# A change to a kernel

A Trainium2 kernel in Tile. Each change is traced through the code before it is run; then its result is given, and at the end why.

## The inputs

From the reference program:

~~~python
D_MODEL = 1024
BATCH = 1
SEQ = 2048
DEPTH = 1
HEAD_DIM = 64
ATT_HEADS = 8
ATT_KV_HEADS = 2
ATT_GROUP = ATT_HEADS // ATT_KV_HEADS
ATT_WIDTH = ATT_HEADS * HEAD_DIM
KV_WIDTH = ATT_KV_HEADS * HEAD_DIM
WINDOW = 128
BLOCK = 128
RWKV_HEADS = 8
RWKV_WIDTH = RWKV_HEADS * HEAD_DIM
DECAY_LORA = 64
AAA_LORA = 64
MV_LORA = 32
GATE_LORA = 128
MIX_WIDTH = ATT_WIDTH + RWKV_WIDTH
ATT_IN = ATT_WIDTH + 2 * KV_WIDTH
RWKV_IN_SIZES = (RWKV_WIDTH, RWKV_WIDTH, RWKV_WIDTH, DECAY_LORA, AAA_LORA, GATE_LORA)
SHIFT_WIDTH = sum(RWKV_IN_SIZES)
IN_WIDTH = ATT_IN + SHIFT_WIDTH
D_FF = 2816
CONV_WIDTH = 3
RMS_EPS = 1e-5
LNX_EPS = 64e-5
NEG_INF = -1e30
kernel_name = "hymba_swa_sink_alibi_rwkv7_convglu"
_first_inputs = setup_inputs
_narrow_inputs = setup_inputs
~~~

The reference program's inputs, by name, type and shape:

~~~text
x: float32 [1, 2048, 1024]
norm1_g: float32 [1, 1024]
w_in: float32 [1, 1024, 2560]
attn_sinks: float32 [1, 8]
shift_mu: float32 [1, 1792]
w0: float32 [1, 512]
w2: float32 [1, 64, 512]
a0: float32 [1, 512]
a2: float32 [1, 64, 512]
g2: float32 [1, 128, 512]
k_k: float32 [1, 512]
k_a: float32 [1, 512]
r_k: float32 [1, 512]
lnx_g: float32 [1, 512]
lnx_b: float32 [1, 512]
v0: float32 [0, 512]
v1: float32 [0, 512, 32]
v2: float32 [0, 32, 512]
w_out: float32 [1, 1024, 1024]
norm2_g: float32 [1, 1024]
ffn_w_gate: float32 [1, 1024, 2816]
ffn_w_up: float32 [1, 1024, 2816]
conv_w: float32 [1, 3, 2816]
conv_b: float32 [1, 2816]
ffn_w_down: float32 [1, 2816, 1024]
final_g: float32 [1024]
~~~

## The kernel

This version passes the check below. Parts that the changes do not touch are left out, as marked.

~~~python
import math
from contextlib import ExitStack
import concourse.bass as bass
import concourse.tile as tile
from concourse import mybir
from concourse.bass import ds
from concourse.masks import make_identity
from concourse._compat import with_exitstack
F32 = mybir.dt.float32
F32R = mybir.dt.float32r
AF = mybir.ActivationFunctionType
ALU = mybir.AluOpType
# ... lines 13 to 15 left out
P = 128
T = 2048
D = 1024
NK = D // P
BLK = 512
# ... lines 21 to 37 left out
def hybrid_trunk_kernel(
    ctx: ExitStack,
    tc: tile.TileContext,
    x, norm1_g, w_in, attn_sinks, shift_mu, w0, w2, a0, a2, g2, k_k, k_a, r_k,
    lnx_g, lnx_b, w_out, norm2_g, ffn_w_gate, ffn_w_up, conv_w, conv_b, ffn_w_down,
    final_g, out,
):
# ... lines 45 to 56 left out
    def tr_(**kw):
        in_order("pe", nc.tensor.transpose(**kw))
    def act(*args, **kw):
        in_order("act", nc.scalar.activation(*args, **kw))
# ... lines 61 to 79 left out
    gtt = gordered("tensor_tensor")
    gts = gordered("tensor_scalar")
    gcopy = gordered("tensor_copy")
    gmemset = gordered("memset")
    gsel = gordered("affine_select")
    giota = gordered("iota")
    tt = ordered("tensor_tensor")
    stt = ordered("scalar_tensor_tensor")
    tsc = ordered("tensor_scalar")
    vcopy = ordered("tensor_copy")
    recip = ordered("reciprocal")
    scan = ordered("tensor_tensor_scan")
    ttr = ordered("tensor_tensor_reduce")
    vred = ordered("tensor_reduce")
    vtrans = ordered("transpose")
    def f32(ap):
        return ap.bitcast(F32)
    cpool = ctx.enter_context(tc.tile_pool(name="consts", bufs=1))
    dpool = ctx.enter_context(tc.tile_pool(name="dram", bufs=1, space=DRAM))
    ddpool = ctx.enter_context(tc.tile_pool(name="dram2", bufs=3, space=DRAM))
    catT = dpool.tile([2 * RW, T], F32, name="catT")
    x2d = dpool.tile([T, D], F32, name="x2d")
    hTd = dpool.tile([P, NK, T], F32, name="hTd")
    ident = cpool.tile([P, P], F32, name="ident")
    make_identity(nc, ident)
    mhalf = cpool.tile([P, 8], F32, name="mhalf")
    nc.vector.memset(mhalf, -0.5)
    def dma(**kw):
        i = nc.sync.dma_start(**kw)
        if order.get("prologue", True):
            in_order("sp", i)
    xf = x[0]
    x_t = xf.rearrange("(n p) d -> n p d", p=P)
    cat3 = catT.rearrange("(k p) t -> p k t", p=P)
    w_in3 = w_in[0].rearrange("(k p) c -> p k c", p=P)
    out_t = out[0].rearrange("(n p) d -> n p d", p=P)
    x2_t = x2d.rearrange("(n p) d -> n p d", p=P)
    def rms_scale(pool, xt, sq, name):
        ms = pool.tile([P, 1], F32, tag="ms", name=f"ms_{name}", bufs=4)
        act(sq, xt, AF.Square, scale=1.0 / 32.0, accum_out=ms)
        rs = pool.tile([P, 1], F32, tag="rs", name=f"rs_{name}", bufs=4)
        gts(out=ms, in0=ms, scalar1=RMS_EPS, scalar2=None, op0=ALU.add)
        gtt(out=rs, in0=ms, in1=mhalf[:, 0:1], op=ALU.pow)
        return rs
    def mm3(ps, passes, first=True, last=True):
        n = len(passes)
        for i, (lh, ll, rh, rl) in enumerate(passes):
            mm(out=ps, lhsT=lh, rhs=rh, start=first and i == 0, stop=False)
            mm(out=ps, lhsT=lh, rhs=rl, start=False, stop=False)
            mm(out=ps, lhsT=ll, rhs=rh, start=False, stop=last and i == n - 1)
    with ExitStack() as A:
        acon = A.enter_context(tc.tile_pool(name="acon", bufs=1))
        hp = A.enter_context(tc.tile_pool(name="hp", bufs=1))
        wp = A.enter_context(tc.tile_pool(name="wp", bufs=2))
        sp = A.enter_context(tc.tile_pool(name="sp", bufs=2))
        tp = A.enter_context(tc.tile_pool(name="tp", bufs=1))
        pp = A.enter_context(tc.tile_pool(name="pp", bufs=2))
        ap_ = A.enter_context(tc.tile_pool(name="attn", bufs=1))
        ps_mm = A.enter_context(tc.tile_pool(name="ps_mm", bufs=2, space=PSUM))
        ps_pre = A.enter_context(tc.tile_pool(name="ps_pre", bufs=2, space=PSUM))
        ps_at = A.enter_context(tc.tile_pool(name="ps_at", bufs=2, space=PSUM))
        ps_ch = A.enter_context(tc.tile_pool(name="ps_ch", bufs=1, space=PSUM))
        xs0 = []
        for i in range(2):
            t_ = pp.tile([P, NCH, 2, P], F32, tag="W", name=f"x_{i}").rearrange("p c s t -> p (c s t)")
            xs0 += [t_[:, :D], t_[:, D:]]
        def tmp512(name, dt=F32, n=BLK):
            return tp.tile([P, n], dt, tag="t", name=name, bufs=3)
        def fin512(name):
            return tp.tile([P, BLK], F32, tag="f", name=name, bufs=2)
        def pre(name):
# ... lines 151 to 187 stand in the diff
        ones2 = acon.tile([P, 2], F32, name="ones2")
        onesb = acon.tile([P, P], F32, name="onesb")
        cent = acon.tile([P, P], F32, name="cent")
        rmask = acon.tile([P, NCH, C], mybir.dt.bfloat16, name="rmask")
        cmask = acon.tile([P, 2, C], F32, name="cmask")
        cmb = cmask.rearrange("p s t -> p (s t)").unsqueeze(1)
        qsc = acon.tile([P, 4], F32, name="qsc")
        bias = acon.tile([P, 256], F32, name="bias")
        kTh = acon.tile([P, 5, P], F32R, name="kTh")
        kTl = acon.tile([P, 5, P], F32R, name="kTl")
        vth = acon.tile([P, 5, P], F32R, name="vth")
        vtl = acon.tile([P, 5, P], F32R, name="vtl")
        NE = 3
        Es = [acon.tile([P, NCH, C + 1], F32, name=f"E{i}") for i in range(NE)]
# ... lines 202 to 211 stand in the diff
            ts_(out=w0h, in0=w0h, scalar1=0.5, scalar2=None, op0=ALU.mult)
            ts_(out=a0h, in0=a0h, scalar1=0.5, scalar2=None, op0=ALU.mult)
            ts_(out=nkk, in0=kk_, scalar1=-1.0, scalar2=None, op0=ALU.mult)
            ts_(out=hka, in0=ka_, scalar1=0.5, scalar2=None, op0=ALU.mult)
            ts_(out=oka, in0=ka_, scalar1=-0.5, scalar2=1.0, op0=ALU.mult, op1=ALU.add)
        def mixer_consts():
            nc.vector.memset(ones2, 0.0)
            nc.vector.memset(ones2[0:64, 0:1], 1.0)
            nc.vector.memset(ones2[64:128, 1:2], 1.0)
            nc.vector.memset(onesb, 0.0)
            nc.vector.memset(onesb[0:64, 0:64], 1.0)
            nc.vector.memset(onesb[64:128, 64:128], 1.0)
            stt(out=cent, in0=onesb, scalar=-1.0 / HD, in1=ident, op0=ALU.mult, op1=ALU.add)
            nc.vector.memset(rmask, 1.0)
            nc.vector.memset(rmask[:, :, 0:1], 0.0)
            nc.vector.memset(cmask, 1.0)
            for r in (0, 64):
                for s in (0, 1):
                    gsel(out=cmask[r:r + 64, s, :], in_=cmask[r:r + 64, s, :], pattern=[[1, C]],
                                            compare_op=ALU.is_gt if s == 0 else ALU.is_ge, fill=0.0, base=0,
                                            channel_multiplier=-1)
            for e in Es:
                nc.vector.memset(e[:, :, 0:1], 1.0)
            for t_ in TTs:
                gmemset(t_, 0.0)
            for s_ in state:
                nc.vector.memset(s_, 0.0)
            disti = tmp512("disti", mybir.dt.int32, 256)
            giota(disti, pattern=[[1, 256]], base=-128, channel_multiplier=-1)
            vcopy(out=bias, in_=disti)
            gsel(out=bias, in_=bias, pattern=[[-1, 256]], compare_op=ALU.is_ge,
                                    fill=NEG * 256.0, base=128, channel_multiplier=1)
            gsel(out=bias, in_=bias, pattern=[[1, 256]], compare_op=ALU.is_gt,
                                    fill=NEG * 256.0, base=0, channel_multiplier=-1)
            for j in range(4):
                nc.vector.memset(qsc[0:64, j:j + 1], 0.125 * 2.0 ** (j + 1))
                nc.vector.memset(qsc[64:128, j:j + 1], 0.125 * 2.0 ** (j + 5))
        def rcols(i):
            return [w_in3[:, :, ATT_IN + i * P:ATT_IN + (i + 1) * P]]
        tiles = [["wa", "k0", "r0", "gd", "v0"], ["k1", "r1", "v1", "ak", "av"], ["q0", "k2", "r2", "v2", "q1"],
                 ["k3", "r3", "v3", "q2", "q3"]]
        def wcols(nm):
            if nm in ("wa", "gd"):
                return rcols(12 if nm == "wa" else 13)
            if nm in ("ak", "av"):
                return [w_in3[:, :, 512:640] if nm == "ak" else w_in3[:, :, 640:768]]
            j = int(nm[1])
            if nm[0] == "q":
                return [w_in3[:, :, 64 * j:64 * j + 64], w_in3[:, :, 256 + 64 * j:320 + 64 * j]]
            return rcols({"r": 0, "k": 4, "v": 8}[nm[0]] + j)
        wseq = [(f"{nm}_{b}", wcols(nm)) for b in range(NBLK) for ph in tiles for nm in ph]
        wo_src = [w_out[0, 256 * m:256 * m + 256].rearrange("(k p) d -> p k d", p=P) for m in range(4)]
        wseq += [(f"wo{m}", wo_src[m]) for m in range(1, 4)]
        wseq += [(f"c{i}", [cat3[:, :, i * P:(i + 1) * P]]) for i in range(NOA)]
        wready = []
        wstage = []
        def w_dma():
            if not wseq:
                return
            name, srcs = wseq.pop(0)
            w32 = wp.tile([P, NK, P], F32, tag="w32", name=f"w32_{name}", bufs=2)
            o = 0
            if name[:2] == "wo":
                dma(out=w32.rearrange("p (k a) c -> p k (a c)", k=2), in_=srcs[:, :, 0:BLK])
                srcs = []
            for s in srcs:
                n = s.shape[-1]
                dma(out=w32[:, :, o:o + n], in_=s)
                o += n
            wstage.append((name, w32))
        def w_split(half):
            if wstage and wstage[0][0][:2] == "wo":
                return
            if half == 0:
# ... lines 286 to 288 left out
                wready.append((name, wp.tile([P, NK, P], F32R, tag="wh", name=f"wh_{name}"),
                               wp.tile([P, NK, P], F32R, tag="wl", name=f"wl_{name}")))
# ... lines 291 to 295 left out
            act(wh[:, ks], w32[:, ks], AF.Copy)
            gtt(out=wl[:, ks], in0=w32[:, ks], in1=f32(wh[:, ks]), op=ALU.subtract)
# ... lines 298 to 302 left out
        def defer(us, fn, key=None):
            clk["n"] += 1
            todo.append((clk["t"] + us, clk["n"], fn, key))
# ... lines 306 to 315 left out
        def t_in_proj(F, b, name, done):
            box = {}
            def piece(k):
                def go():
                    if k == 0:
                        nm, box["h"], box["l"] = wready.pop(0)
                        assert nm == f"{name}_{b}", (nm, name, b)
# ... lines 323 to 328 left out
                        box["ps"] = ps_mm.tile([P, BLK], F32, tag="mm", name=f"pin_{name}_{b}")
                    hh, hl = H[b]
                    for kk in (k, k + 1):
                        mm3(box["ps"], [(box["h"][:, kk], box["l"][:, kk], hh[kk], hl[kk])], first=kk == 0, last=kk == NK - 1)
                    if k == NK - 2:
                        done(box["ps"])
                return go
            for k in range(0, NK, 2):
                F.append((1.3, piece(k)))
        def wo_load():
            H["wo"] = sp.tile([P, D], F32, tag="x", name="wo_0", bufs=1)
            dma(out=H["wo"].rearrange("p (k c) -> p k c", k=2), in_=wo_src[0][:, :, 0:BLK])
        def wo_block():
            h_tiles(NBLK)
            def go(m):
# ... lines 344 to 348 left out
                for k in range(2):
                    hh, hl = (t_[2 * m + k] for t_ in H[NBLK])
                    act(hh, v[:, k], AF.Copy)
                    f = tt if k else gtt
                    f(out=hl, in0=v[:, k], in1=f32(hh), op=ALU.subtract)
# ... lines 354 to 360 left out
        def t_oproj(F, i):
            box = {}
            def piece(k):
                def go():
                    if k == 0:
                        need(f"h_{NBLK}")
                        nm, box["h"], box["l"] = wready.pop(0)
                        assert nm == f"c{i}"
                        w_split(0)
                        box["ps"] = ps_mm.tile([P, BLK], F32, tag="mm", name=f"poa_{i}")
                        box["x"] = tmp512(f"xr_{i}")
                        dma(out=box["x"], in_=x_t[i][:, 0:BLK])
# ... lines 373 to 375 left out
                    for kk in (k, k + 1):
                        mm3(box["ps"], [(box["h"][:, kk], box["l"][:, kk], wh_[kk], wl_[kk])], first=kk == 0, last=kk == NK - 1)
                    if k == NK - 2:
                        tt(out=box["x"], in0=box["ps"], in1=box["x"], op=ALU.add)
                        dma(out=x2_t[i][:, 0:BLK], in_=box["x"])
                return go
            for k in range(0, NK, 2):
                F.append((1.3, piece(k)))
        def shift_into(b, i, dst, name, then=None):
            def done(ps):
                tmp = tmp512(f"sh_{name}_{b}")
                act(tmp, ps, AF.Copy, scale=omu[:, i:i + 1])
                act(carry[:, b % 2, i:i + 1], ps[:, BLK - 1:BLK], AF.Copy)
# ... lines 389 to 396 left out
        def ht_load(i):
            if i < 4:
                xt = xs0[i]
            else:
                xt = sp.tile([P, D], F32, tag="x", name=f"x_{i}", bufs=1)
                dma(out=xt, in_=x_t[i])
            junk = tmp512(f"sq_{i}", mybir.dt.bfloat16, D)
# ... lines 404 to 406 left out
        def ht_tr(i, q):
            ps = pre(f"pth_{i}_{q}").rearrange("p (k t) -> p k t", k=4)
            for k in range(4):
                tr_(out=ps[:, k], in_=H["x", i][:, (4 * q + k) * P:(4 * q + k + 1) * P], identity=ident)
            is_ = slice(i * P, (i + 1) * P)
            ht = tmp512(f"ht_{i}_{q}").rearrange("p (k t) -> p k t", k=4)
            for k in range(4):
                act(ht[:, k], ps[:, k], AF.Copy, scale=n1g[:, 4 * q + k:4 * q + k + 1])
            dma(out=hTd[:, 4 * q:4 * q + 4, is_], in_=ht)
        def h_tiles(b):
            H[b] = ([hp.tile([P, BLK], F32R, tag=f"hh{k}", name=f"hh_{b}_{k}") for k in range(NK)],
                    [hp.tile([P, BLK], F32R, tag=f"hl{k}", name=f"hl_{b}_{k}") for k in range(NK)])
        def ht0(q, kk):
            pool, tag = ((ps_pre, "pre"), (ps_at, "at"))[kk % 2]
            ps = pool.tile([P, BLK], F32, tag=tag, name=f"pth_{q}_{kk}")[:, :2 * P]
            ts_ = slice(2 * q * P, 2 * q * P + 2 * P)
            for i in range(2):
                tr_(out=ps[:, i * P:(i + 1) * P], in_=xs0[2 * q + i][:, kk * P:(kk + 1) * P], identity=ident)
            hh, hl = (t_[kk][:, ts_] for t_ in H[0])
            act(hh, ps, AF.Copy, scale=n1g[:, kk:kk + 1])
            stt(out=hl, in0=ps, scalar=n1g[:, kk:kk + 1], in1=f32(hh), op0=ALU.mult, op1=ALU.subtract)
        def h_split(b):
            hh, hl = H[b]
            for k in range(NK):
                def go(k=k):
                    act(hh[k], f32(hl[k]), AF.Copy)
                    if k % 3 == 2:
                        gtt(out=hl[k], in0=f32(hl[k]), in1=f32(hh[k]), op=ALU.subtract)
                    else:
                        defer(0.6, lambda: tt(out=hl[k], in0=f32(hl[k]), in1=f32(hh[k]), op=ALU.subtract), f"h_{b}")
                defer(1.5 + 0.6 * k, go, f"h_{b}")
        def h_block(b):
            h_tiles(b)
            for k in range(NK):
                dma(out=f32(H[b][1][k]), in_=hTd[:, k, b * BLK:(b + 1) * BLK])
            h_split(b)
        def t_block(F, b):
            def wa2(ua):
# ... lines 445 to 447 left out
                act(xh, ua, AF.Copy)
                gtt(out=xl, in0=ua, in1=f32(xh), op=ALU.subtract)
                H[b, "wa"] = (xh, xl)
            def gd2(ug):
                act(ug, ug, AF.Tanh, scale=0.5)
                gts(out=ug, in0=ug, scalar1=0.5, scalar2=0.5, op0=ALU.mult, op1=ALU.add)
                def go():
                    gh = wp.tile([P, BLK], F32R, tag="gh", name=f"gh_{b}")
                    gl = wp.tile([P, BLK], F32R, tag="gl", name=f"gl_{b}")
                    act(gh, ug, AF.Copy)
                    gtt(out=gl, in0=ug, in1=f32(gh), op=ALU.subtract)
                    H[b, "gd"] = (gh, gl)
                defer(1.2, go, f"gd_{b}")
            def wa_done(ps):
                u = tmp512(f"wa_{b}")
                shift_into(b, 12, u, "wa", lambda: wa2(u))(ps)
            def gd_done(ps):
                u = tmp512(f"gd_{b}")
                shift_into(b, 13, u, "gd", lambda: gd2(u))(ps)
            return {"wa": wa_done, "gd": gd_done}
        def t_kv(F, b):
            def ak_done(ps):
# ... lines 470 to 475 left out
                act(kh, ps, AF.Copy)
                defer(0.8, lambda: tt(out=kl, in0=ps, in1=f32(kh), op=ALU.subtract), f"kv_{b}")
            def av_done(ps):
                vc = tmp512(f"vc_{b}")
                act(vc, ps, AF.Copy)
                H[b, "vc"] = vc
            def vtr():
# ... lines 483 to 486 left out
                pt = pre(f"pvt_{b}").rearrange("p (n t) -> p n t", n=4)
                for n in range(4):
                    tr_(out=pt[:, n], in_=H[b, "vc"][:, n * P:(n + 1) * P], identity=ident)
                act(vth[:, 1:], pt, AF.Copy)
                defer(0.8, lambda: tt(out=vtl[:, 1:], in0=pt, in1=f32(vth[:, 1:]), op=ALU.subtract), f"kv_{b}")
# ... lines 492 to 494 left out
        def t_prep(F, n):
# ... lines 496 to 501 left out
            def k_done(ps):
                kT = S["k"] = pp.tile([P, BLK], F32, tag="k", name=f"k_{u}", bufs=1)
                def sq():
                    kk2 = S["kk2"] = tp.tile([P, BLK], F32, tag="n2b", name=f"kk2_{u}")
                    act(kk2, kT, AF.Square, scale=kk_[:, jc])
                shift_into(b, 4 + j, kT, f"k{j}", sq)(ps)
            def pss():
                need(f"k{j}_{b}")
                need(f"k{j}_{b}")
                ps = pre(f"pss_{u}")
                mm(out=ps[0:2, :], lhsT=ones2, rhs=S["kk2"], start=True, stop=True)
                ssb = tmp512(f"ssb_{u}")[0:2]
                act(ssb, ps[0:2, :], AF.Copy)
                nd = ddpool.tile([2, BLK], F32, tag="nd", name=f"nd_{u}")
                dma(out=nd, in_=ssb)
                S["nq"] = tp.tile([P, 8], F32, tag="nq", name=f"nq_{u}")
                dma(out=S["nq"], in_=nd.rearrange("h (q t) -> (h q) t", t=8))
# ... lines 519 to 524 left out
            def norm():
# ... lines 526 to 529 left out
                dma(out=nd2.rearrange("h (q t) -> (h q) t", t=8), in_=nq)
                n2b = S["n2b"] = tp.tile([P, BLK], F32, tag="n2b", name=f"n2b_{u}")
                for hh in range(2):
                    dma(out=n2b[hs[hh]], in_=nd2[hh:hh + 1, :].broadcast_to([64, BLK]))
            def pw_():
# ... lines 535 to 537 left out
                pw = pre(f"pw_{u}")
                mm3(pw, [(lwh[0:64, js], lwl[0:64, js], xh[0:64], xl[0:64])])
                sw = S["En"] = tp.tile([P, BLK], F32, tag="En", name=f"sw_{u}")
# ... lines 541 to 549 left out
            def lora():
                xh, xl = H[b, "wa"]
                pa = pre(f"pa_{u}")
                mm3(pa, [(lwh[64:128, js], lwl[64:128, js], xh[64:128], xl[64:128])])
                BK = tp.tile([P, NCH, 2, C], F32, tag="BK", name=f"BK_{u}")
# ... lines 555 to 558 left out
                am = S["kp"] = tp.tile([P, BLK], F32, tag="am", name=f"am_{u}")
                gts(out=v3(am), in0=at, scalar1=hka[:, jc], scalar2=oka[:, jc], op0=ALU.mult, op1=ALU.add)
                gts(out=at, in0=at, scalar1=0.5, scalar2=0.5, op0=ALU.mult, op1=ALU.add)
            def ew1():
                need(f"k{j}_{b}")
                gtt(out=S["kp"], in0=S["kp"], in1=S["k"], op=ALU.mult)
            def ew2():
                stt(out=S["at"], in0=v3(S["k"]), scalar=kk_[:, jc], in1=S["at"], op0=ALU.mult, op1=ALU.mult)
            def ew3():
# ... lines 568 to 570 left out
                gtt(out=BK[:, :, 1], in0=v3(S["kp"]), in1=v3(S["En"]), op=ALU.mult)
            def ew4():
                gtt(out=S["BK4"][:, :, 0], in0=S["at"], in1=v3(S["En"]), op=ALU.mult)
# ... lines 574 to 580 left out
            S["pss"], S["pw"], S["lora"], S["norm"], S["ew"] = pss, pw_, lora, norm, (ew1, ew2, ew3, ew4, ew5, ew6)
            S["done"] = dict(k=k_done, r=r_done, v=v_done)
        def t_x(F, n):
# ... lines 584 to 594 left out
                        S["SV"] = pp.tile([P, NCH, 2, C], F32, tag="SV", name=f"SV_{u}")
# ... lines 596 to 605 left out
            def pbk(hh):
                def go():
                    BKt, BK = S["BKt"], S["BK"]
                    s, o = hs[hh], hs[1 - hh]
                    pt = v3(pre(f"pbk_{u}_{hh}"))
                    for c in range(NCH):
                        tr_(out=pt[:, c], in_=BK[s, c, :], identity=ident[s, s])
                    if hh == 0:
                        act(BKt[:, :, hh], pt, AF.Copy)
                    else:
                        act(BKt[s, :, hh], pt[o], AF.Copy)
                        act(BKt[o, :, hh], pt[s], AF.Copy)
                return go
            def pb():
                ps = pre(f"pb_{u}")
                mm(out=ps, lhsT=onesb, rhs=S["rk"], start=True, stop=True)
                bv = S["bv"] = tp.tile([P, BLK], F32, tag="bv", name=f"bv_{u}", bufs=2)
                tt(out=bv, in0=ps, in1=S["v"], op=ALU.mult)
            def px(q, hh):
                def go():
# ... lines 626 to 628 left out
                    ps = pre(f"px_{u}_{q}_{hh}").rearrange("p (c t) -> p c t", c=4)
                    for c in range(4):
                        mm(out=ps[:, c], lhsT=S["BK"][s, 4 * q + c, :], rhs=W[s, 4 * q + c, hh, :], start=True, stop=True)
                    tt(out=XB[s, cs, :], in0=ps[0:64], in1=cmb[0:64].broadcast_to([64, 4, P]), op=ALU.mult)
                    act(W[o, cs, hh, :], ps[64:128], AF.Copy)
# ... lines 634 to 636 left out
            def inv_in():
                XB = S["XB"]
                dL = ddpool.tile([2, NCH, 2, 32, 32], F32, tag="dL", name=f"dL_{u}")
                for hh in range(2):
                    for d in range(2):
                        r0 = 64 * hh + 32 * d
                        dma(out=dL[hh, :, d].rearrange("c i t -> i c t"),
                                          in_=XB[r0:r0 + 32, :, 32 * d:32 * d + 32])
                S["LL"] = tp.tile([P, 32, 32], F32, tag="LL", name=f"LL_{u}")
                M = S["M"] = tp.tile([P, 8, 32], F32, tag="M", name=f"M_{u}")
# ... lines 647 to 651 left out
                dma(out=S["LL"], in_=dLf.unsqueeze(0).broadcast_to([4, 32, 32, 32]))
            def pv():
                SV = S["SV"]
                ps = pre(f"pv_{u}").rearrange("p (q h v) -> p q h v", q=4, h=2)
# ... lines 656 to 659 left out
                for e in range(2):
                    for hh in range(2):
                        act(SV4[hs[1 - hh], :, e, hh, :], ps[hs[e], :, hh, :], AF.Copy)
            def subst():
                M, LL = S["M"], S["LL"]
                for i in range(31):
# ... lines 666 to 668 left out
                    def mul(i=i, m=m, w=w, box=box):
                        Mt = tp.tile([P, 96], F32, tag="Mt", name=f"Mt_{u}_{i}")
                        box["m"] = Mt[:, :m * w].rearrange("p (k t) -> p k t", k=m)
                        tt(out=box["m"], in0=M[:, :m, i:i + 1].broadcast_to([P, m, w]),
                           in1=LL[:, i:i + 1, i + 1:].broadcast_to([P, m, w]), op=ALU.mult)
# ... lines 674 to 681 left out
            def inv_out():
                M = S["M"]
                dT = ddpool.tile([2, NCH, 2, 32, 32], F32, tag="dT", name=f"dT_{u}")
                dma(out=dT.rearrange("h c d (k g) t -> g (h c d) k t", g=4), in_=M)
                TT = S["TT"] = TTs[n % 2]
                for hh in range(2):
                    for d in range(2):
                        r0 = 64 * hh + 32 * d
                        dma(out=TT[r0:r0 + 32, :, 32 * d:32 * d + 32],
                                          in_=dT[hh, :, d].rearrange("c i t -> i c t"))
            def merge0():
                S["T11"] = tp.tile([P, NCH, 32], F32, tag="T11", name=f"T11_{u}")
                vtrans(out=S["T11"], in_=S["TT"][:, :, 0:32])
            def merge1():
                TT, XB, T11 = S["TT"], S["XB"], S["T11"]
                ph = pre(f"ph_{u}")[:, 0:256].rearrange("p (c t) -> p c t", c=NCH)
                Hs = S["Hs"] = fin512(f"Hs_{u}")[:, 0:256].rearrange("p (c t) -> p c t", c=NCH)
# ... lines 699 to 702 left out
                for hh in range(2):
                    up = slice(64 * hh + 32, 64 * hh + 64)
                    act(Hs[up], ph[up], AF.Copy)
            def merge2():
                TT, Hs = S["TT"], S["Hs"]
                ph = pre(f"ph2_{u}")[:, 0:256].rearrange("p (c t) -> p c t", c=NCH)
# ... lines 709 to 712 left out
                for hh in range(2):
                    lo = slice(64 * hh, 64 * hh + 32)
                    act(TT[lo, :, 32:64], ph[lo], AF.Copy)
            return dict(writes=writes, pbk=pbk, pb=pb, px=px, inv_in=inv_in, pv=pv, subst=subst, subst_to=subst_to, inv_out=inv_out,
                        merge0=merge0, merge1=merge1, merge2=merge2)
        def chain(n, fill):
# ... lines 719 to 724 left out
            for c in range(NCH):
                pc = ps_ch.tile([P, 3, C], F32, tag="ch", name=f"pc_{u}_{c}")
                Se = tp.tile([P, C], F32, tag="Se", name=f"Se_{u}_{c}", bufs=2)
                Pt = tp.tile([P, C], F32, tag="Pt", name=f"Pt_{u}_{c}", bufs=2)
                eC = E[:, c, C:C + 1]
                for hh, s in enumerate(hs):
                    mm(out=pc[s, 0], lhsT=W[:, c, hh, 0:C], rhs=SV[:, c, hh, :], start=True, stop=True)
                act(Pt, pc[:, 0], AF.Copy)
                def y1(c=c, pY=pY):
                    for hh, s in enumerate(hs):
# ... lines 735 to 737 left out
                for hh, s in enumerate(hs):
                    act(Se[s], SV[s, c, hh, :], AF.Copy, scale=eC[s])
# ... lines 740 to 744 left out
                for hh, s in enumerate(hs):
                    mm(out=pc[s, 1], lhsT=TT[s, c, :], rhs=Pt[s], start=True, stop=True)
                vcopy(out=SV[hs[0], c, 0, :], in_=pc[hs[0], 1])
                act(SV[hs[1], c, 1, :], pc[hs[1], 1], AF.Copy)
                fill()
                for hh, s in enumerate(hs):
                    mm(out=pc[s, 2], lhsT=BKt[:, c, hh, :], rhs=SV[:, c, hh, :], start=True, stop=True)
                if c < NCH - 1:
                    for hh, s in enumerate(hs):
# ... lines 754 to 756 left out
                for hh, s in enumerate(hs):
                    mm(out=pY[s, c], lhsT=XB[s, c, C:2 * C], rhs=SV[s, c, hh, :], start=False, stop=True)
                fill()
            Y = S["Y"] = tp.tile([P, NCH, C], F32, tag="Y", name=f"Y_{u}")
            ysq = fin512(f"ysq_{u}")
            def go0():
                act(Y, pY, AF.Copy)
                act(ysq, pY.rearrange("p c v -> p (c v)"), AF.Square, scale=0.125)
                defer(2.5, go1, f"y_{u}")
            var = tp.tile([P, 8], F32, tag="var", name=f"var_{u}")
            def go1():
                vred(out=var, in_=v3(ysq), axis=AX.X, op=ALU.add)
                gts(out=var, in0=var, scalar1=LNX_EPS, scalar2=None, op0=ALU.add)
                gtt(out=var, in0=var, in1=mhalf, op=ALU.pow)
                defer(1.5, go2, f"y_{u}")
            def go2():
                gtt(out=Y, in0=Y, in1=var.unsqueeze(2).broadcast_to([P, NCH, C]), op=ALU.mult)
            defer(0.1, go0, "ycopy")
        def t_out(n):
# ... lines 776 to 780 left out
            def py(hh):
                def go():
                    if hh == 0:
# ... lines 784 to 786 left out
                        S["yl"] = fin512(f"yl_{u}")
                    yl, s = S["yl"], hs[hh]
                    ps = pre(f"py_{u}_{hh}")
                    for c in range(NCH):
                        tr_(out=ps[0:64, c * C:(c + 1) * C], in_=S["Y"][s, c], identity=ident[s, s])
                    act(yl[s], ps[0:64], AF.Identity, scale=lxg[s, jc], bias=lxb[s, jc])
                    if hh == 1:
                        gtt(out=yl, in0=yl, in1=S["bv"], op=ALU.add)
                return go
            def pg():
# ... lines 797 to 799 left out
                ps = pre(f"pg_{u}")
                mm3(ps, [(lgh[:, js], lgl[:, js], gh, gl)])
                yo = fin512(f"yo_{u}")
                tt(out=yo, in0=ps, in1=S["yl"], op=ALU.mult)
                dma(out=catT[RW + j * P:RW + (j + 1) * P, b * BLK:(b + 1) * BLK], in_=yo)
            return py, pg
        def q_done(b, j):
            def done(ps):
                qh = ap_.tile([P, BLK], F32R, tag="qh", name=f"qh{j}_{b}", bufs=2)
                ql = ap_.tile([P, BLK], F32R, tag="ql", name=f"ql{j}_{b}", bufs=2)
                act(qh, ps, AF.Copy, scale=qsc[:, j:j + 1])
                defer(0.8, lambda: stt(out=ql, in0=ps, scalar=qsc[:, j:j + 1], in1=f32(qh), op0=ALU.mult, op1=ALU.subtract),
# ... lines 812 to 814 left out
        def t_attn(n):
# ... lines 816 to 819 left out
            def scores(q2, g):
                def go():
# ... lines 822 to 830 left out
                    Pm = S[q2, g] = ap_.tile([P, 2, 256], F32, tag="P", name=f"P_{u}", bufs=2)
                    m = ap_.tile([P, 2], F32, tag="m", name=f"m_{u}", bufs=2)
                    nm = ap_.tile([P, 2], F32, tag="nm", name=f"nm_{u}", bufs=2)
                    es = ap_.tile([P, 2], F32, tag="es", name=f"es_{u}", bufs=2)
                    sm = ap_.tile([P, 2], F32, tag="sm", name=f"sm_{u}", bufs=2)
                    pS = ps_at.tile([P, 2, 256], F32, tag="at", name=f"pS_{u}")
                    for e in range(2):
                        qb = 2 * q2 + e
                        w0 = w0_(q2, e)
                        kks = slice(qb + w0 // P, qb + 2)
                        qs = slice(qb * P, (qb + 1) * P)
                        mm3(pS[:, e, w0:], [(qh[gs, qs], ql[gs, qs], kTh[gs, kks].rearrange("p n t -> p (n t)"),
                                             kTl[gs, kks].rearrange("p n t -> p (n t)"))])
                    for e in range(2):
                        w0 = w0_(q2, e)
                        ttr(out=Pm[:, e, w0:], in0=pS[:, e, w0:], in1=bias[:, w0:],
                                                       scale=2.0 ** -(hd + 1), scalar=sinkb[:, hd:hd + 1], op0=ALU.add,
                                                       op1=ALU.max, accum_out=m[:, e:e + 1])
                    tsc(out=nm, in0=m, scalar1=-1.0, scalar2=None, op0=ALU.mult)
                    tt(out=es, in0=nm, in1=sinkb[:, hd:hd + 1].broadcast_to([P, 2]), op=ALU.add)
                    def go1():
                        act(es, es, AF.Exp)
                        for e in range(2):
                            w0 = w0_(q2, e)
                            act(Pm[:, e, w0:], Pm[:, e, w0:], AF.Exp, bias=nm[:, e:e + 1], accum_out=sm[:, e:e + 1])
                        defer(1.2, go2, f"p_{u}")
                    def go2():
                        tt(out=sm, in0=sm, in1=es, op=ALU.add)
                        recip(out=sm, in_=sm)
                        for e in range(2):
                            w0 = w0_(q2, e)
                            tsc(out=Pm[:, e, w0:], in0=Pm[:, e, w0:], scalar1=sm[:, e:e + 1], scalar2=None, op0=ALU.mult)
                    defer(1.5, go1, f"p_{u}")
                return go
            def ptr(q2, g):
                def go():
                    u = f"{b}_{j}_{q2}_{g}"
                    e0 = 1 if (b == 0 and q2 == 0) else 0
                    need(f"p_{u}")
                    need(f"p_{u}")
                    Pm = S[q2, g]
                    pT = ps_at.tile([P, 4, P], F32, tag="at", name=f"pT_{u}")
                    for i in range(e0, 4):
                        tr_(out=pT[:, i], in_=Pm[:, i // 2, (i % 2) * P:(i % 2 + 1) * P], identity=ident)
                    th = S["th", g] = ap_.tile([P, 4, P], F32R, tag="pth", name=f"pth_{u}")
                    tl = S["tl", g] = ap_.tile([P, 4, P], F32R, tag="ptl", name=f"ptl_{u}")
                    act(th[:, e0:], pT[:, e0:], AF.Copy)
                    defer(0.6, lambda: tt(out=tl[:, e0:], in0=pT[:, e0:], in1=f32(th[:, e0:]), op=ALU.subtract), f"t_{u}")
                return go
            def pv(q2, g):
                def go():
                    u = f"{b}_{j}_{q2}_{g}"
                    e0 = 1 if (b == 0 and q2 == 0) else 0
                    assert H["vb"] == b
                    need(f"t_{u}")
                    th, tl = S["th", g], S["tl", g]
                    gs = hs[g]
                    pO = ps_at.tile([P, 2, P], F32, tag="at", name=f"pO_{u}")
                    for e in range(2):
                        qb = 2 * q2 + e
                        mm3(pO[0:64, e], [(vth[:, qb + kb, gs], vtl[:, qb + kb, gs], th[:, 2 * e + kb], tl[:, 2 * e + kb])
                                          for kb in range(e0 if e == 0 else 0, 2)])
                    act(S["o"][gs, q2 * 256:(q2 + 1) * 256], pO[0:64].rearrange("p e q -> p (e q)"), AF.Copy)
                    if q2 == 1:
                        r0 = 64 * (4 * g + j)
                        dma(out=catT[r0:r0 + 64, b * BLK:(b + 1) * BLK], in_=S["o"][gs])
                return go
            return scores, ptr, pv
        NU = NBLK * NPAIR
        MS = 0.0
        MINQ = 1.0
        SB0, SB1 = 6.5, 17.0
        TS = 21.5
        ATS = [((7, 9, 17, 18), (11, 14, 19, 21), (13, 16, 20.5, 23)),
               ((4, 6, 13.5, 15.5), (9, 12, 18, 21), (11, 14, 20, 23)),
               ((4, 6, 13.5, 15.5), (9, 12, 18, 21), (11, 14, 20, 23)),
# ... lines 907 to 915 stand in the diff
            order["prologue"] = n < -1
            blk = PR and pn % NPAIR == 0
            dense, other = [], []
            def at(pos, cost, fn):
                other.append((pos, cost, fn))
            def slot(i, cost, fn):
                at((i + 0.3) / 24, cost, fn)
            if 0 <= xn < NU:
                X = U[xn]["X"] = t_x(None, xn)
                X["writes"](0)()
                X["writes"](2)()
                slot(0, 0.0, X["writes"](1))
                slot(0.5, 0.0, X["writes"](3))
                for i, (q, hh) in enumerate(((0, 0), (1, 0), (0, 1), (1, 1))):
                    slot(0.5 * i if blk or pn == NU else i, 0.86, X["px"](q, hh))
                slot(1.6 if blk else 3.1, 0.0, X["inv_in"])
                slot(1.7 if blk else 4, 0.43, X["pbk"](0))
                slot(2 if blk else 6, 0.43, X["pbk"](1))
                slot(13, 0.86, X["pb"])
                slot(3 if blk else 8, 0.86, X["pv"])
                slot(SB0, 0.0, X["subst"])
                for i in range(1, 31):
                    slot(SB0 + (SB1 - SB0) * i / 30, 0.0, X["subst_to"](i))
                slot(SB1 + 0.1, 0.0, X["inv_out"])
                slot(TS, 0.0, X["merge0"])
                slot(22, 0.4, X["merge1"])
                slot(23, 0.4, X["merge2"])
            if 0 <= on < NU:
                py, pg = t_out(on)
                slot(9, 0.43, py(0))
                slot(10, 0.43, py(1))
                slot(12, 0.65, pg)
            if 0 <= an < NU:
                sc, pt, pv = t_attn(an)
                ss = ATS[an % NPAIR]
                for f, c, sl in zip((sc, pt, pv), (0.65, 0.43, 0.65), ss):
                    for i in range(4):
                        slot(sl[i], c, f(i // 2, i % 2))
            head = []
            if vtr_next is not None:
                slot(1, 0.43, vtr_next)
                vtr_next = None
            if PR:
                b, j = divmod(pn, NPAIR)
                if pn == NU - 1:
                    slot(20, 0.0, wo_load)
                if b + 1 < NBLK:
                    i = 4 * (b + 1) + j
                    slot(14 if n == -2 else 4, 0.0, lambda i=i: ht_load(i))
                    slot(20 if n == -2 else 14, 0.43, lambda i=i: ht_tr(i, 0))
                    slot(22 if n == -2 else 16, 0.43, lambda i=i: ht_tr(i, 1))
                if blk:
                    if b == 0:
                        head.append((0.0, lambda: h_tiles(0)))
                        head.append((0.0, lambda: [ht_load(i) for i in range(4)]))
                        for q in range(2):
                            for k in range(NK):
                                if q and k == 4:
                                    head.append((0.0, lambda: [w_split(0), w_split(1)]))
                                head.append((0.43, lambda q=q, k=k: ht0(q, k)))
                    else:
                        slot(-1.5, 0.0, lambda: h_block(b))
                done = {}
                if j == 0:
                    done = t_block(None, b)
                elif j == 1:
                    done, vtr_next = t_kv(None, b)
                t_prep(None, pn)
                S = U[pn]
                for nm in tiles[j]:
                    if nm[0] == "q":
                        fn = q_done(b, int(nm[1]))
                    else:
                        fn = done.get(nm) or S["done"][nm[0]]
                    t_in_proj(dense, b, nm, fn)
                    if nm[0] == "k":
                        dense.append((0.65, S["pw"]))
                    elif nm[0] == "r":
# ... lines 994 to 1000 stand in the diff
                    dense.insert(min(vi + o, len(dense)), (0.0, fn))
            if not PR and n < NU + 1:
                if pn == NU:
                    slot(-1.5, 0.0, wo_block)
                for i in {NU: range(5), NU + 1: range(5, 11), NU + 2: range(11, NOA)}[pn]:
                    t_oproj(dense, i)
            dense = head + dense
            other.sort(key=lambda t: t[0])
            total = sum(c for c, _ in dense) + sum(c for _, c, _ in other)
            hops = 3 * NCH
            dstart = 2.4 / 24 if (blk and n >= 0) or pn == NU else -1.0
            st = dict(done=0.0, hop=0, turn=1)
            def run_until(lim):
                while True:
                    o = bool(other) and other[0][0] <= lim
                    d = bool(dense) and (st["done"] + 0.5 * dense[0][0] <= total * lim or lim >= 1.0) and lim >= dstart
                    if o and (not d or st["turn"] == 0):
                        _, c, fn = other.pop(0)
                        st["turn"] = 1 if c > 0 else 0
                    elif d:
                        c, fn = dense.pop(0)
                        st["turn"] = 0
                    else:
                        break
                    tick(c)
                    fn()
                    st["done"] += c
            def fill():
                st["hop"] += 1
                was = st["done"]
                tick(0.25)
                run_until(MS + (1 - MS) * st["hop"] / hops)
                while dense and st["done"] - was < MINQ:
                    c, fn = dense.pop(0)
                    tick(c)
                    fn()
                    st["done"] += c
            if n == NU:
                tick(1e9)
            if 0 <= n < NU:
                chain(n, fill)
            for i in range(20):
                run_until(i / 19)
            run_until(2.0)
    order["on"] = False
    with ExitStack() as B:
        h2 = B.enter_context(tc.tile_pool(name="h2", bufs=1))
        sp = B.enter_context(tc.tile_pool(name="fsp", bufs=2))
        wp = B.enter_context(tc.tile_pool(name="fwp", bufs=2))
        ps_gu = B.enter_context(tc.tile_pool(name="ps_gu", bufs=4, space=PSUM))
        ps_dn = B.enter_context(tc.tile_pool(name="ps_dn", bufs=4, space=PSUM))
        O = ExitStack()
        op_ = O.enter_context(tc.tile_pool(name="op", bufs=1))
        n2g = h2.tile([P, NK], F32, name="n2g")
        nc.gpsimd.dma_start(out=n2g, in_=norm2_g[0].rearrange("(j p) -> p j", p=P))
        wg3 = ffn_w_gate[0].rearrange("(k p) f -> p k f", p=P)
        wu3 = ffn_w_up[0].rearrange("(k p) f -> p k f", p=P)
        def split_w(src, tag, name, bufs, pool=wp):
            s = wp.tile([P, D], F32, tag="st", name=f"s_{name}", bufs=3)
            sv = s.rearrange("p (k f) -> p k f", k=NK) if len(src.shape) == 3 else s
            nc.sync.dma_start(out=sv, in_=src)
            a = pool.tile([P, D], F32R, tag=tag + "h", name=f"h_{name}", bufs=bufs)
            l = pool.tile([P, D], F32R, tag=tag + "l", name=f"l_{name}", bufs=bufs)
            act(a, s, AF.Copy)
            nc.gpsimd.tensor_tensor(out=l, in0=s, in1=f32(a), op=ALU.subtract)
            return a, l
        def wo_half(e):
            wo = []
            for k in range(NK):
                if k % 2 == 0:
# ... lines 1071 to 1074 left out
                act(a, s[:, k % 2], AF.Copy)
                tt(out=l, in0=s[:, k % 2], in1=f32(a), op=ALU.subtract)
                wo.append((a, l))
            return wo
        def o_job(wo, i, e, dst=None):
# ... lines 1080 to 1082 left out
            mm3(ps, [(chh[:, k * P:(k + 1) * P], cll[:, k * P:(k + 1) * P], *wo[k]) for k in range(NK)])
# ... lines 1084 to 1088 left out
        def half_tiles(hf):
            hh = [h2.tile([P, HALF], F32R, tag=f"h2h{k}", name=f"h2h_{hf}_{k}") for k in range(NK)]
            hl = [h2.tile([P, HALF], F32R, tag=f"h2l{k}", name=f"h2l_{hf}_{k}") for k in range(NK)]
            acc = [sp.tile([P, D], F32, tag="acc", name=f"acc_{hf}_{n}", bufs=8) for n in range(8)]
            return hh, hl, acc
        def half_prep(hf, hh, hl, acc, q):
            xs = []
            for n in range(4):
# ... lines 1097 to 1103 left out
                xs.append(xn)
            for k in range(NK):
                ps = ps_gu.tile([P, 512], F32, tag="gu", name=f"pt2_{hf}_{q}_{k}")
                for n in range(4):
                    nc.tensor.transpose(out=ps[:, n * P:(n + 1) * P], in_=xs[n][:, k * P:(k + 1) * P], identity=ident)
                qs = slice(q * 512, q * 512 + 512)
                act(hh[k][:, qs], ps, AF.Copy, scale=n2g[:, k:k + 1])
                stt(out=hl[k][:, qs], in0=ps, scalar=n2g[:, k:k + 1], in1=f32(hh[k][:, qs]), op0=ALU.mult, op1=ALU.subtract)
# ... lines 1112 to 1134 left out
        nc.gpsimd.dma_start(out=fgb, in_=final_g.rearrange("(o d) -> o d", o=1).broadcast_to([P, D]))
# ... lines 1136 to 1138 left out
        for hf in range(NHALF):
# ... lines 1140 to 1144 left out
            def gate_up(f):
# ... lines 1146 to 1150 left out
                for q in range(2):
                    qs = slice(q * 512, q * 512 + 512)
                    pg = ps_gu.tile([P, 512], F32, tag="gu", name=f"pg_{hf}_{f}_{q}")
                    mm3(pg, [(gh[:, k * P:(k + 1) * P], gl[:, k * P:(k + 1) * P], hh[k][:, qs], hl[k][:, qs]) for k in range(NK)])
                    pu = ps_gu.tile([P, 512], F32, tag="gu", name=f"pu_{hf}_{f}_{q}")
                    mm3(pu, [(uh[:, k * P:(k + 1) * P], ul[:, k * P:(k + 1) * P], hh[k][:, qs], hl[k][:, qs]) for k in range(NK)])
# ... lines 1157 to 1162 left out
                    if hf < NHALF - 1 or q == 0:
                        act(halo[:, f, :], pg[:, 510:512], AF.Copy)
                    act(cc, cc, AF.Silu)
                    tt(out=cc, in0=pu, in1=cc, op=ALU.mult)
                    act(ah[:, qs], cc, AF.Copy)
                    nc.gpsimd.tensor_tensor(out=al[:, qs], in0=cc, in1=f32(ah[:, qs]), op=ALU.subtract)
                return ah, al
            def down(fts, acts):
                ws = [split_w(ffn_w_down[0, f * P:(f + 1) * P, :], "wd", f"d_{hf}_{f}", GRP + 1, fp) for f in fts]
                for n in range(8):
                    ns = slice(n * P, (n + 1) * P)
                    for e in range(2):
                        es = slice(512 * e, 512 * e + 512)
                        ps = ps_dn.tile([P, 512], F32, tag="dn", name=f"pd_{hf}_{fts[0]}_{n}_{e}")
                        mm3(ps, [(a[0][:, ns], a[1][:, ns], w[0][:, es], w[1][:, es]) for a, w in zip(acts, ws)])
                        tt(out=acc[n][:, es], in0=ps, in1=acc[n][:, es], op=ALU.add)
            pend = None
            for f0 in range(0, NF, GRP):
                fts = list(range(f0, min(NF, f0 + GRP)))
# ... lines 1182 to 1191 left out
_INS = ['x', 'norm1_g', 'w_in', 'attn_sinks', 'shift_mu', 'w0', 'w2', 'a0', 'a2', 'g2', 'k_k', 'k_a', 'r_k',
        'lnx_g', 'lnx_b', 'w_out', 'norm2_g', 'ffn_w_gate', 'ffn_w_up', 'conv_w', 'conv_b', 'ffn_w_down', 'final_g']
_OUTS = [((1, 2048, 1024), 'float32')]
def kernel(**inputs):
# ... lines 1196 to 1202 left out
    for name in _INS:
        a = _np.ascontiguousarray(inputs[name])
        arrays[f"in_{name}_dram"] = a
        args.append(nc.dram_tensor(f"in_{name}_dram", a.shape, _mybir.dt.from_np(a.dtype), kind="ExternalInput").ap())
    for i, (shape, dtype) in enumerate(_OUTS):
        dt = _mybir.dt.from_np(_np.dtype(dtype))
        args.append(nc.dram_tensor(f"out_{i}_dram", shape, dt, kind="ExternalOutput").ap())
# ... lines 1210 to 1214 left out
~~~

## The check

Each version is built for the chip and then run in the instruction-level simulator with its race detector on. The run must end, and the outputs must be finite and agree with the reference within bounds. A version can fail by a data race, a semaphore race, a deadlock, NaN or inf, wrong values, a read of memory that it has not written, or a refusal by the build. The simulator fills memory that was never written with NaN and refuses most reads of bytes that still belong to an earlier tile. Tile gives a tile its slot at its first write; tiles of one tag take their slots in the order in which the code first writes them, while other ready work may be reordered; a deadlock over slots is found when the kernel is built.

## Change 1, to the kernel above

~~~diff
--- before.py
+++ after.py
@@ -151,37 +151,51 @@
             return ps_pre.tile([P, BLK], F32, tag="pre", name=name)
         dma(out=xs0[0], in_=x_t[0])
         chans = dict(n1g=norm1_g, mu=shift_mu, w0h=w0, a0h=a0, kk=k_k, ka=k_a, rk=r_k, lxg=lnx_g, lxb=lnx_b)
-        ncol = sum(a.shape[1] for a in chans.values()) // P
-        crow = tmp512("crow")[:ncol, :P]
-        cst = acon.tile([P, ncol], F32, name="cst")
-        cv, o = {}, 0
-        for nm, a in chans.items():
-            m = a.shape[1] // P
-            nc.scalar.dma_start(out=crow[o:o + m], in_=a[0].rearrange("(j p) -> j p", p=P))
-            cv[nm] = cst[:, o:o + m]
-            o += m
+        csize = {nm: a.shape[1] // P for nm, a in chans.items()}
+        csts = [acon.tile([P, n], F32, name=f"cst{i}") for i, n in enumerate((NK, sum(csize.values()) - NK))]
+        cgroups = (["n1g"], list(chans)[1:])
+        cv, crows = {}, []
+        for g, cst in zip(cgroups, csts):
+            o = 0
+            for nm in g:
+                cv[nm] = cst[:, o:o + csize[nm]]
+                o += csize[nm]
+        def channel_rows(i):
+            crow = tmp512(f"crow{i}")[:csts[i].shape[1], :P]
+            o = 0
+            for nm in cgroups[i]:
+                dma(out=crow[o:o + csize[nm]], in_=chans[nm][0].rearrange("(j p) -> j p", p=P))
+                o += csize[nm]
+            crows.append(crow)
+        def channel_consts(i):
+            n = csts[i].shape[1]
+            ps = pre(f"pcst{i}")[:, :n]
+            tr_(out=ps, in_=crows[i], identity=ident[:n, :n])
+            vcopy(out=csts[i], in_=ps)
         n1g, mu, w0h, a0h, kk_, ka_, rk_, lxg, lxb = cv.values()
+        channel_rows(0)
         for i in range(1, 4):
             dma(out=xs0[i], in_=x_t[i])
         lwh = acon.tile([P, RW], F32R, name="lwh")
         lwl = acon.tile([P, RW], F32R, name="lwl")
         lgh = acon.tile([P, RW], F32R, name="lgh")
         lgl = acon.tile([P, RW], F32R, name="lgl")
+        lora = []
+        def lora_load():
+            for nm, srcs in (("lw", (w2, a2)), ("lg", (g2,))):
+                t = tmp512(f"{nm}32")
+                n = P // len(srcs)
+                for i, src in enumerate(srcs):
+                    dma(out=t[i * n:(i + 1) * n], in_=src[0])
+                lora.append(t)
         def lora_weights():
-            lw32 = tmp512("lw32")
-            nc.scalar.dma_start(out=lw32[0:64], in_=w2[0])
-            nc.scalar.dma_start(out=lw32[64:128], in_=a2[0])
-            act(lwh, lw32, AF.Copy)
-            gtt(out=lwl, in0=lw32, in1=f32(lwh), op=ALU.subtract)
-            lg32 = tmp512("lg32")
-            nc.scalar.dma_start(out=lg32, in_=g2[0])
-            act(lgh, lg32, AF.Copy)
-            gtt(out=lgl, in0=lg32, in1=f32(lgh), op=ALU.subtract)
+            for t, h, l in zip(lora, (lwh, lgh), (lwl, lgl)):
+                act(h, t, AF.Copy)
+                gtt(out=l, in0=t, in1=f32(h), op=ALU.subtract)
         omu = acon.tile([P, 14], F32, name="omu")
         carry = acon.tile([P, 2, 14], F32, name="carry")
         nc.vector.memset(carry, 0.0)
         sinkb = acon.tile([P, 8], F32, name="sinkb")
-        nc.scalar.dma_start(out=sinkb, in_=attn_sinks[0:1, :].broadcast_to([P, 8]))
         nkk = acon.tile([P, 4], F32, name="nkk")
         hka = acon.tile([P, 4], F32, name="hka")
         oka = acon.tile([P, 4], F32, name="oka")
@@ -202,10 +216,6 @@
         TTs = [acon.tile([P, NCH, C], F32, name=f"TT{i}") for i in range(2)]
         state = [acon.tile([P, C], F32, name=f"state{j}") for j in range(NPAIR)]
         hs = [slice(0, 64), slice(64, 128)]
-        def channel_consts():
-            ps = pre("pcst")[:, :ncol]
-            tr_(out=ps, in_=crow, identity=ident[:ncol, :ncol])
-            vcopy(out=cst, in_=ps)
         def channel_scales():
             ts_ = tsc
             ts_(out=omu, in0=mu, scalar1=-1.0, scalar2=1.0, op0=ALU.mult, op1=ALU.add)
@@ -907,9 +917,12 @@
                ((4, 6, 12, 14), (9, 11.5, 16.5, 19), (11, 13.5, 18.5, 21))]
         vtr_next = None
         w_dma()
+        channel_rows(1)
         w_dma()
+        lora_load()
+        dma(out=sinkb, in_=attn_sinks[0:1, :].broadcast_to([P, 8]))
         mixer_consts()
-        channel_consts()
+        channel_consts(0)
         for n in range(-2, NU + 1):
             pn, xn, an, on = n + 2, n + 1, n, n - 1
             PR = pn < NU
@@ -994,7 +1007,7 @@
                         dense.append((0.9, S["pss"]))
                         dense.append((0.65, S["lora"]))
                 if n == -2:
-                    dense.insert(1, (0.0, lambda: [channel_scales(), lora_weights()]))
+                    dense.insert(1, (0.0, lambda: [channel_consts(1), channel_scales(), lora_weights()]))
                 ews = S["ew"]
                 vi = [i for i, d in enumerate(dense) if d[1] is S["lora"]][0] + 1
                 for fn, o in ((ews[5], 8), (ews[4], 6), (ews[3], 5), (ews[2], 4), (S["norm"], 3), (ews[1], 2), (ews[0], 1)):
~~~

### Trace

**Step 1. The diff in order.**
- Hunk 1a: the single `cst` becomes `csts[0]` ([P, 8], n1g) and `csts[1]` (the other eight vectors). The single `crow` becomes two tiles `crow0` and `crow1` of pool `tp`, tag "t". Loads move from the scalar queue to `dma` on sync.
- Hunk 1b: `channel_consts(i)` takes a "pre" PSUM tile, transposes `crows[i]`, and copies to `csts[i]`.
- Hunk 1c: `lora_load` takes two more tag "t" tiles, `lw32` and `lg32`, and fills them by DMA. `lora_weights` only splits them.
- Hunk 1d: the `sinkb` DMA moves later, to the sync queue.
- Hunk 2: the old `channel_consts` goes.
- Hunk 3: the call order becomes w_dma, channel_rows(1), w_dma, lora_load, sinkb, mixer_consts, channel_consts(0).
- Hunk 4: `channel_consts(1)` joins the lambda inserted in `dense` at n = -2.

**Step 2. Shapes and indices of the constants.** The vectors are n1g 1024/128 = 8 columns, mu SHIFT_WIDTH = 1536+64+64+128 = 1792, which is 14 columns, and w0, a0, kk, ka, rk, lxg, lxb with 4 each if each is 512 wide, which is 28. The total is 50, so `csts[1]` is [P, 42]. `crow1` is [42, 128] within a [128, 512] tile. `cgroups[1]` is `list(chans)[1:]`, and `cv` is filled n1g first, so `cv.values()` unpacks in the same order as before. The transpose input [42, 128] with `ident[:42, :42]` gives [128, 42] in one bank of PSUM. Both operands start at partition 0, and the copy out of PSUM is by VectorE, which may read it. The shapes hold.

**Step 3. Who writes the operands of the first users?** `n1g` is read by `ht0` activations; `channel_consts(0)` is traced before the loop. `mu`, `w0h`, `a0h`, `kk_` and `ka_` are read by `channel_scales`, in the same lambda after `channel_consts(1)`. The first `shift_into` comes from `done`, called when k == NK-2, so it comes after dense element 1. `sinkb` is written before the first attention at n = 0. Each name has its writer traced first, so no unwritten read appears here.

**Step 4. The slots of tag "t".** `tmp512` is `tp.tile([P, n], dt, tag="t", name=name, bufs=3)`. The tiles with this tag, in order of first write:
1. `crow0`: `channel_rows(0)`.
2. `crow1`: `channel_rows(1)`.
3. `lw32`: `lora_load`.
4. `lg32`: `lora_load`.
5. `disti`: `mixer_consts`, `giota(disti, ...)`.
6. `sq_0`, `sq_1` and so on: `ht_load`.

Tiles 1 to 3 fill all three slots. Tile 4 needs one released. The last reader of `crow0` is the `tr_` in `channel_consts(0)`. Does that transpose depend on anything stuck? It reads `crow0` and `ident`, writes the first "pre" tile `pcst0`, and is the first printed transpose on PE. Nothing printed holds it, although it is traced after `mixer_consts`. So `lg32` obtains the slot of `crow0`.

**Step 5. Tile 5, `disti`.** The three slots now hold `crow1`, `lw32` and `lg32`. Which reader releases one of them?
- `crow1` is read by `tr_(out=ps, in_=crows[1], ...)` in `channel_consts(1)`.
- `lw32` and `lg32` are read by `act(h, t, AF.Copy)` and the `gtt` in `lora_weights`.

Both calls are in the lambda that `dense.insert(1, ...)` places for n = -2. After the insertion the code does `dense = head + dense`. For pn = 0, `blk` holds and b == 0, so the head contains `h_tiles(0)`, the four `ht_load`, and sixteen `ht0` calls. The release of any slot is therefore traced after four `ht_load` and sixteen `ht0`. Trace order alone is not yet a cycle, so the dependences must be followed.

**Step 6. Does the transpose of `crow1` wait on the head?** `channel_consts(1)` takes `pre("pcst1")`. Tag "pre" has two slots, and its first writes are in code order: `pcst0`, then the even-kk tiles of `ht0` (pth_0_0, pth_0_2, ..., eight in all), then `pcst1`. The transposes also go through `in_order("pe", ...)`, whose body is left out. Even without it, `pcst1` is first written after those eight tiles of its tag.

The first "pre" tile of `ht0` takes the second slot. The next, pth_0_2, needs `pcst0` released, which waits for `vcopy(out=csts[0], in_=ps)`. The third needs pth_0_0 released by its `act` and `stt`. All must run before `pcst1` is written.

**Step 7. Does the head wait on `disti`?** First path: `ht_load(i)` for i = 0 to 3 creates `junk = tmp512(f"sq_{i}", ...)`, tag "t". The lines that use it (404 to 406) are left out, but the printed `rms_scale(pool, xt, sq, name)` has the signature for it and writes `sq`. Its first write comes after that of `disti` in the tag's order. How `rs` reaches `xs0` before the transposes lies in the unprinted lines, so this path is likely rather than closed.

Second path: `vcopy(out=bias, in_=disti)` in `mixer_consts` reads `disti`, and `vcopy(out=csts[0], in_=ps)` is traced after it on VectorE. `vcopy` is `ordered("tensor_copy")`, made as `tt`, `stt` and `tsc` are; its body is unprinted, but beside `in_order("pe")` and `in_order("act")` its name says it chains VectorE work. With that chain, the copy of `pcst0` waits for the copy of `disti`, as does every `stt` of `ht0`.

**Step 8. The cycle closed.** `giota(disti)` needs a slot, so the transpose of `crow1` (or the lora splits) must run. That transpose needs `pcst1`, behind the `ht0` tiles. Those need `pcst0` released by a VectorE copy behind `vcopy(out=bias, in_=disti)`, and x scaled through a `sq_` tile that is itself behind `disti`. The `disti` copy needs `giota`. The cycle meets itself on both paths.

Could the lora splits break it? They would release `lw32` by `act` and `gtt`. The `act` goes through `in_order("act")`, after the `ht0` activations that read the transposes, and the `gtt` is chained on GpSimd behind `giota` itself. A slot of `lw32` needs both readers, so that way is shut too.

**Step 9. Comparison with the earlier count.** Formerly the order was `crow`, `disti`, then the `sq_` tiles, with `lw32` and `lg32` first written inside the lambda. `disti` had the second of three slots with no wait, and `crow` was released before the head. The two tiles added by `lora_load` plus a late `crow1` make the difference.

**Step 10. Remaining places.** The sync queue: `lg32`'s DMA waits for the transpose of `crow0`, whose DMA precedes it, and `xs0` loads are issued earlier, so that queue is not a second cycle. The space of `csts` equals the former [P, 50] up to padding. The splits of `lw32` and `lg32` by `P // len(srcs)` give 64 and 128 rows, as before.

**Step 11. Weighing.** The slot cycle on tag "t" is present on every schedule, given tag order and the chains. No race or wrong value is met before it. The forecast is that the builder finds a deadlock over the slots, with `disti` waiting for `crow1`, `lw32` or `lg32`.

Verdict before the run: it deadlocks (chance of passing: 4 in 100).

### Result

The version deadlocked.

~~~text
DeadlockException: Deadlock detected!
Tile M_0_1_1235 (needed by I-1236, InstMemset from kernel.py::76) is waiting for a slot of tag 'M' of pool 'tp' (bufs=1); all of that tag's slots are held by M_0_0_701.
Tile SV_0_2_1968 (needed by I-1969, InstTensorCopy from kernel.py::76) is waiting for a slot of tag 'SV' of pool 'pp' (bufs=2); all of that tag's slots are held by SV_0_0_635, SV_0_1_1125.
Tile disti_188 (needed by I-189, InstIota from kernel.py::76) is waiting for a slot of tag 't' of pool 'tp' (bufs=3); all of that tag's slots are held by crow1_148, lg32_162, lw32_159.
Tile w32_r0_0_318 (needed by I-319, InstDMACopy from kernel.py::108) is waiting for a slot of tag 'w32' of pool 'wp' (bufs=2); all of that tag's slots are held by w32_k0_0_157, w32_wa_0_146.
If the tiles on a line above must be live at the same time, raise bufs= for their tag or give some of them another tag.
  line 1223, in kernel: with _tile.TileContext(nc, schedule_with_timeline_sim=True) as tc:
~~~

## Trying a fix

Steps 5 to 8 found it: the line for disti_188 names crow1_148, lg32_162 and lw32_159 in the 3 slots of tag 't'. A repair must also leave room for `sq_`, so both lora tiles move to `fin512`, whose 2 slots are idle then.

~~~diff
--- before.py
+++ after.py
@@ -184,5 +184,5 @@
         def lora_load():
             for nm, srcs in (("lw", (w2, a2)), ("lg", (g2,))):
-                t = tmp512(f"{nm}32")
+                t = fin512(f"{nm}32")
                 n = P // len(srcs)
                 for i, src in enumerate(srcs):
~~~

Tag "t" now sees `crow0`, `crow1`, `disti`, then `sq_0`; only `crow1` stays through the head, and two slots rotate. The lora tiles fill both slots of tag "f" until `lora_weights`, before the first printed `Hs`. Both tags already have 2 KiB slots, so no space is added. The risk is an unprinted early user of "f" or a hidden fault in the sync order, which weighs little. Chance of passing: 88 in 100.

The patched version passed the check.

The pass confirms that two slots of tag "f" for `lw32` and `lg32` leave tag "t" enough; it was not run on a chip. It does not prove the cause's "must also leave room for `sq_`": the write of that tile is in left-out lines, so this is likely only. The patch cures the fault and keeps the early loads. It leaves one slot of "t" held by `crow1` through the head, as change 1 made it, and it holds both slots of "f" until `lora_weights` has read them.

## Why change 1 failed

The check's text gives the deciding rule: tiles of one tag are first written in code order, and each needs a free slot at that write. If every slot is held by a tile whose last reader depends on the next tile of the tag, no slot is freed and that tile never gets one. Before the change one `crow` was read ahead of the head, and the lora tiles were first written beside their own readers in the lambda.

On a chip. The build stops while the instructions are being ordered, so no program exists and nothing reaches a chip.

The trace in hindsight. The forecast was right. Steps 4 and 5 decided it: five tiles against three slots, with the three holders that the message names. Recounts agree: 8 + 42 = 50 columns, eight even-kk `ht0` tiles in "pre", sixteen `ht0` calls. Steps 6, 7 and 8 rested partly on left-out lines: the bodies of `in_order`, `ordered` and `gordered`, and the use of the `sq_` tile. The deadlock does not show which of the two paths in step 7 closes the cycle, and neither does the pass of the patched version, since it frees slots for both `disti` and the `sq_` tiles.

To carry over. When a change makes loads earlier but leaves their readers late, list the tiles of the shared tag in first-write order against `bufs`, and check whether the reader that frees a slot depends on work standing behind the next tile of that tag.
